# A change to a kernel

A Trainium2 kernel in Tile. Each change is traced through the code before it is run; then its result is given, and at the end why.

## The inputs

From the reference program:

~~~python
D_MODEL = 1024
BATCH = 1
SEQ = 256
DEPTH = 2
N_META = 16
D_MIX = D_MODEL
ATTN_WIDTH = D_MIX // 2
CONV_CH = D_MIX - ATTN_WIDTH
N_ATTN_HEADS = 4
V_HEAD_DIM = ATTN_WIDTH // N_ATTN_HEADS
HEAD_DIM = V_HEAD_DIM // 2
QK_WIDTH = N_ATTN_HEADS * 2 * HEAD_DIM
IN_WIDTH = 2 * QK_WIDTH + ATTN_WIDTH + 2 * CONV_CH
CONV_WIDTH = 31
D_FF = -(-8 * D_MODEL // (3 * 256)) * 256
ROPE_THETA = 10000.0
Q_BLOCK = 128
NORM_EPS = 1e-5
DEPTH_2 = 1
GDN_HEADS = 8
GDN_DK = 128
GDN_DV = 128
GDN_CONV = 4
GDN_CHUNK = 64
DIL_PATTERN = ((128, 1), (512, 4), (2048, 16))
DIL_HEADS_PER_GROUP = 4
DIL_HD = 128
DIL_BLOCK = 128
N_EXPERTS = 64
TOP_K = 8
N_GROUPS = 8
TOPK_GROUPS = 4
D_EXPERT = 256
D_SHARED = 256
ROUTE_SCALE = 2.5
MOE_TOKEN_BLOCK = 512
EPS = 1e-6
GDN_QK_W = GDN_HEADS * GDN_DK
GDN_V_W = GDN_HEADS * GDN_DV
N_DIL_GROUPS = len(DIL_PATTERN)
DIL_HEADS = N_DIL_GROUPS * DIL_HEADS_PER_GROUP
DIL_W = DIL_HEADS * DIL_HD
DIL_OUT_W = DIL_HEADS_PER_GROUP * DIL_HD
def setup_inputs(seed=0):
    out = dict(first_inputs(seed))
    for name, value in second_inputs(seed + 1).items():
        if name != "x":
            out[name + "_2"] = value
    return out
def setup_inputs(seed=0):
    import zlib
    import numpy as np
    out = dict(_drawn_inputs(seed))
    spreads = {}
    factors = {'gdn_norm_g_2': 3.454, 'dil_q_norm_g_2': 6.506, 'dil_k_norm_g_2': 4.086}
    for name, (base, spread) in spreads.items():
        noise = np.random.default_rng([zlib.crc32(name.encode()), seed]).standard_normal(out[name].shape)
        drawn = base * np.exp(spread * noise) if base else spread * noise
        out[name] = __import__('jax').numpy.asarray(drawn.astype(out[name].dtype))
    for name, factor in factors.items():
        out[name] = (out[name] * factor).astype(out[name].dtype)
    return out
~~~

## The kernel

This version passes the check below. Parts that the changes do not touch are left out, as marked.

~~~python
import math
from contextlib import ExitStack
import numpy as np
import concourse.bass as bass
import concourse.tile as tile
from concourse import mybir
from concourse._compat import with_exitstack
F32 = mybir.dt.float32
F32R = mybir.dt.float32r
I32 = mybir.dt.int32
AF = mybir.ActivationFunctionType
OP = mybir.AluOpType
NM, S, D = 16, 256, 1024
T = NM + S
QT = ((0, 16), (16, 128), (144, 128))
KC = D // 128
# ... lines 17 to 26 left out
AHEAD = 5
PR0 = 9
ORDER = ("svacpnwwww", "svacpnwwww")
GQ, GK, GV, GZ, GB, DQ, DK, DV, GA, GBB = 0, 1024, 2048, 3072, 4096, 4112, 5648, 7184, 8720, 9744
BIG = 1e6
LEAD = 6
MANY = {128: 4, 64: 22, 32: 32}
RANK = {128: LEAD, 64: LEAD + MANY[128], 32: 64 - MANY[32]}
CAP = np.array([64] * LEAD + [c for c, n in MANY.items() for _ in range(n)])
# ... lines 36 to 41 stand in the diff
    a = np.arange(128)
    c0, c1, c2, c3 = {}, {}, {}, {}
    c0["ident"] = np.eye(128)
    c0["ones"] = np.ones((128, 128))
    c0["triu"] = (a[:, None] <= a[None, :])
    p = np.zeros((128, 128))
    for m in range(128):
        if m % 64 < 32:
# ... lines 50 to 70 left out
    c3["slot"] = np.tile(np.arange(128)[None, :] + 1 - BIG, (128, 1))
# ... lines 72 to 74 left out
    for n, v in (("keyc", key), ("row", e), ("cap", CAP)):
# ... lines 76 to 85 left out
def dap(src, off, dims):
    return bass.AP(tensor=src.tensor, offset=src.offset + off, ap=dims)
def body(tc, I, out, dbg=None, stages=("b1", "mix", "moe")):
    ctx = ExitStack()
    with ctx:
        K(ctx, tc, I, out, dbg or {}).run(stages)
class K:
    def __init__(s, ctx, tc, I, out, dbg):
        s.ctx, s.tc, s.nc, s.I, s.out, s.dbg = ctx, tc, tc.nc, I, out, dbg
        nc = tc.nc
        s.nraw, s.nhi, s.late = 3, 3, False
        s.V, s.A, s.PE, s.G, s.SP = nc.vector, nc.scalar, nc.tensor, nc.gpsimd, nc.sync
        s.cp = ctx.enter_context(tc.tile_pool(name="cp", bufs=1))
        s.wp = ctx.enter_context(tc.tile_pool(name="wp", bufs=1))
        s.hp = ctx.enter_context(tc.tile_pool(name="hp", bufs=1))
        s.bp_ = [ctx.enter_context(ExitStack()) for _ in range(2)]
        s.bp = [e.enter_context(tc.tile_pool(name="bp" + n, bufs=1, side=n, reuse_waits="tile"))
                for e, n in zip(s.bp_, ("left", "right"))]
        s.xp = {}
        s.pp_ = ctx.enter_context(ExitStack())
        s.pp = s.pp_.enter_context(tc.tile_pool(name="pp", bufs=1, space=bass.MemoryType.PSUM))
# ... lines 107 to 113 left out
    def mm(s):
        return s.pm() if s.late else s.pp.tile([128, 512], F32, name="mm", bufs=3)
    def ax(s):
        return s.pm() if s.late else s.pp.tile([128, 512], F32, name="ax", bufs=3)
    def dx(s):
        return s.pp.tile([128, 512], F32, name="dx", bufs=2)
    def consts(s, pool, i):
        arr, off = BLOBS[i]
        t = pool.tile([128, arr.shape[1]], F32, name=f"blob{i}")
        s.SP.dma_start(t, s.I[f"blob{i}"])
        return {k: t[:, o:o + n] for k, (o, n) in off.items()}
    def weights(s, src, r0, nk, c0, split=True, ld=None):
        with s.tc.high_priority(offset=PRI):
            ld = ld or src.ap[-2][0]
            raw = s.wp.tile([128, 8, 256], F32, name="raw", bufs=s.nraw)
            s.SP.dma_start(raw[:, :nk], dap(src, r0 * ld + c0, [[ld, 128], [128 * ld, nk], [1, 256]]))
            if not split:
                return raw
            hi = s.wp.tile([128, 8, 256], F32R, name="hi", bufs=s.nhi)
            lo = s.wp.tile([128, 8, 256], F32R, name="lo", bufs=s.nhi)
            h2 = (nk + 1) // 2
            for a, b in ((0, h2), (h2, nk)):
                s.A.copy(hi[:, a:b], raw[:, a:b])
                s.V.tensor_tensor(lo[:, a:b], raw[:, a:b], hi[:, a:b].bitcast(F32), op=OP.subtract)
            return hi, lo
    def mm3(s, ps, w, k, c, x, kx, t0, n, start, stop):
        a, b = w[0][:, k, c:c + 128], w[1][:, k, c:c + 128]
        xh, xl = x[0][:, kx, t0:t0 + n], x[1][:, kx, t0:t0 + n]
        s.PE.matmul(ps[:, :n], a, xh, start=start, stop=False)
        s.PE.matmul(ps[:, :n], a, xl, start=False, stop=False)
        s.PE.matmul(ps[:, :n], b, xh, start=False, stop=stop)
    def block2(s, wb, x, t0, n, bank=None):
        bank = bank or s.mm
        ps = [bank(), bank()]
        tot, i = sum(nk for _, nk, _ in wb), 0
        for w, nk, k0 in wb:
            for k in range(nk):
                for p, c in zip(ps, (0, 128)):
                    s.mm3(p, w, k, c, x, k0 + k, t0, n, i == 0, i == tot - 1)
                i += 1
        return ps
    def tok2(s, w, x):
        ps = [s.mm(), s.mm()]
        for k in range(KC):
            for i, p in enumerate(ps):
# ... lines 159 to 163 left out
        return ps
    def rsqrt(s, out, in_, eps, scale):
        s.A.activation(out, in_, AF.Sqrt, bias=eps[:out.shape[0]], scale=scale)
        s.V.reciprocal(out, out)
    def columns(s, pool, to, names, eng, **kw):
        n = sum(r for _, r in names)
        pv = pool.tile([128, 128], F32, name="pv_" + names[0][0], **kw)
        po, o = {}, 0
        for nme, r in names:
            eng.dma_start(pv[o:o + r, :], dap(s.I[nme], 0, [[128, r], [1, 128]]))
# ... lines 174 to 176 left out
        s.PE.transpose(t[:, :n], pv[:n], s.C["ident"][:n, :n])
# ... lines 178 to 180 left out
    def run(s, stages):
        s.moe_next = "moe" in stages
        tc, cp, V = s.tc, s.cp, s.V
        with tc.high_priority(offset=FIRST):
            s.C = s.consts(cp, 0)
        s.eps5 = cp.tile([128, 1], F32, name="eps5")
        V.memset(s.eps5, 1e-5)
        s.eps6 = cp.tile([128, 1], F32, name="eps6")
        V.memset(s.eps6, 1e-6)
        if "b1" in stages:
            with tc.tile_pool(name="ap1", bufs=1, side="right") as s.ap:
                s.first_block()
        elif "mix" in stages:
            s.h = s.hp.tile([128, KC, T], F32, name="h", bufs=2)
            s.SP.dma_start(s.h, s.I["h_in"])
        if "h" in s.dbg:
            s.SP.dma_start(s.dbg["h"], s.h[:, :, NM:])
        if "mix" in stages:
            with tc.tile_pool(name="ap2", bufs=1, side="right", reuse_waits="tile") as s.ap:
                s.mixer()
        elif "moe" in stages:
            s.mod = cp.tile([128, 6, KC], F32, name="mod")
            s.SP.dma_start(s.mod, s.I["mod_in"])
            s.gf = cp.tile([128, KC], F32, name="gf")
            s.SP.dma_start(s.gf, s.I["gf_in"])
            s.xm = s.hp.tile([128, KC, T], F32, name="xm", tag="h", bufs=2)[:, :, :S]
            s.SP.dma_start(s.xm, s.I["xm_in"])
            with tc.tile_pool(name="ap2", bufs=1, side="right", reuse_waits="tile") as s.ap:
# ... lines 209 to 212 left out
        if "moe" in stages:
# ... lines 214 to 217 left out
            s.pp = s.ctx.enter_context(tc.tile_pool(name="pq", bufs=1, space=bass.MemoryType.PSUM, reuse_waits="tile"))
            s.ap = s.ctx.enter_context(tc.tile_pool(name="ap3", bufs=1, side="right", reuse_waits="tile"))
            s.moe()
    def norm_in(s, h, g, t0, n):
        ap, A, V = s.ap, s.A, s.V
# ... lines 223 to 235 left out
        with s.tc.high_priority(offset=200):
            s.rsqrt(r[:, sl], ss[:, :n], s.eps5, 1.0 / D)
        return (xh, xl), r
    def first_params(s):
        I, V, A, PE, ap, ident = s.I, s.V, s.A, s.PE, s.ap, s.C["ident"]
        cwr = ap.tile([124, 2, 128], F32, name="cwr", tag="sq", bufs=3)
        for l in range(2):
            s.G.dma_start(cwr[:, l, :], dap(I["conv_w"], l * CW * 512, [[128, 124], [1, 128]]))
        cw = ap.tile([128, 2, 124], F32, name="cw")
        t = s.ax()
        for l in range(2):
            PE.transpose(t[:, l * 124:(l + 1) * 124], cwr[:, l, :], ident[:124, :124])
        V.tensor_scalar(cw.rearrange("p a b -> p (a b)"), t[:, :248], 0.5, None, op0=OP.mult)
        lamv = ap.tile([128, 4, 2, 64], F32, name="lamv", tag="vf", bufs=2)
        for i, nme in enumerate(("lam_q1", "lam_k1", "lam_q2", "lam_k2")):
            s.G.dma_start(lamv[:, i], dap(I[nme], 0, [[0, 128], [64, 2], [1, 64]]))
# ... lines 252 to 263 left out
    def first_block(s):
        nc, I, V, A, PE, SP, ap, cp = s.nc, s.I, s.V, s.A, s.PE, s.SP, s.ap, s.cp
        C, ident = dict(s.C), s.C["ident"]
        xin = s.big(0, F32, (2, D))
        xm = s.big(1, F32, (D,))[:NM]
        with s.tc.high_priority(offset=FIRST):
            for o in range(0, D, D // 2):
                SP.dma_start(xin[:, :, o:o + D // 2], dap(I["x"], o, [[D, 128], [128 * D, 2], [1, D // 2]]))
            SP.dma_start(xm, I["meta_tokens"])
            P = s.columns(ap, ap, (("norm1_g", 16), ("b_glu", 16)), SP, tag="scr", bufs=3)
        h = s.hp.tile([128, KC, T], F32, name="h", bufs=2)
        for k in range(KC):
            p = s.ax()
            ks = slice(k * 128, (k + 1) * 128)
            PE.transpose(p[:, 0:NM], xm[:, ks], ident[:NM, :NM])
            for i in range(2):
                PE.transpose(p[:, NM + i * 128:NM + (i + 1) * 128], xin[:, i, ks], ident)
            V.tensor_copy(h[:, k], p[:, :T])
        s.scr, s.row = dict(tag="scr", bufs=3), dict(tag="qraw", bufs=2)
        s.nsq = dict(tag="sq", bufs=3)
        for l in range(2):
            w_in = I["w_in"][l]
# ... lines 286 to 299 left out
            acc = sub(s1, nz, 4)
# ... lines 301 to 320 left out
            for i, (t0, n) in enumerate(((tq, nq), (0, T))):
# ... lines 322 to 324 left out
                for b in range(2):
                    w = s.weights(w_in, 0, 8, 512 * i + 256 * b)
                    for j, p in enumerate(s.block2([(w, 8, 0)], x, t0, n)):
                        raw = ap.tile([128, T], F32, name="qraw", bufs=2)
# ... lines 329 to 379 left out
                at = [s.ap.tile([128, KC * T], F32, name="at", tag=t) for t in ("xl", "xh")]
# ... lines 381 to 498 left out
            ps = [(s.mm, s.mm, s.mm, s.dx, s.dx, s.ax)[j]() for j in range(AHEAD)]
# ... lines 500 to 530 left out
            for b in range(4):
                ws = [(s.weights(I["w_down"][l], k0 * 128, nk, 256 * b), nk, k0) for k0, nk in ((0, 8), (8, 8), (16, 6))]
# ... lines 533 to 539 left out
    def ada(s):
        I, V, A, ap = s.I, s.V, s.A, s.ap
# ... lines 542 to 547 left out
        s.mod = s.cp.tile([128, 6, KC], F32, name="mod")
        s.nada = 0
    def ada_parts(s, n, ws=()):
        V, A, PE, ap = s.V, s.A, s.PE, s.ap
        mod = s.mod.rearrange("p a b -> p (a b)")
        for i in range(s.nada, s.nada + n):
# ... lines 554 to 559 left out
            row = ap.tile([128, 256], F32, name="adarow", **s.row)
# ... lines 561 to 565 left out
    def ada_ahead(s, n):
        ws = []
        for i in range(s.nada, s.nada + n):
            w = s.ap.tile([128, KC, 256], F32, name="wada", tag=("xh", "xl")[len(ws) % 2])
            src = s.I["w_ada_2"][0]
# ... lines 571 to 574 left out
    def mix_begin(s):
        P, V, cp = s.P2, s.V, s.cp
# ... lines 577 to 581 left out
        A, PE, hs = s.A, s.PE, slice(NM, T)
# ... lines 583 to 587 left out
    def mixer(s):
        nc, I, V, A, PE, SP, ap, cp = s.nc, s.I, s.V, s.A, s.PE, s.SP, s.ap, s.cp
        s.C2 = s.consts(ap, 2)
        C, C2, ident = s.C, s.C2, s.C["ident"]
# ... lines 592 to 599 left out
        P, mod, h = s.P2, s.mod, s.h
# ... lines 601 to 609 left out
        with s.tc.high_priority(offset=PRI):
# ... lines 611 to 617 left out
        xh = ap.tile([128, KC, S], F32R, name="hh")
        xl = ap.tile([128, KC, S], F32R, name="hl")
        x = (xh, xl)
        for k in range(KC):
# ... lines 622 to 624 left out
            last = V.scalar_tensor_tensor(xl[:, k], t, mod[:, 0, k:k + 1], xh[:, k].bitcast(F32), op0=OP.add, op1=OP.subtract)
# ... lines 626 to 652 left out
        V.tensor_tensor(yb[1], ybf, yb[0].bitcast(F32), op=OP.subtract)
# ... lines 654 to 666 left out
        for b in range(4):
            sg = []
# ... lines 669 to 702 left out
    def gdn_scalars(s, x, w_in):
        I, V, A, PE, ap = s.I, s.V, s.A, s.PE, s.ap
        raw = ap.tile([128, KC, 16], F32, name="wba", tag="scr", bufs=3)
        hi = ap.tile([128, KC, 16], F32R, name="wbah", tag="scr", bufs=3)
        lo = ap.tile([128, KC, 16], F32R, name="wbal", tag="scr", bufs=3)
# ... lines 708 to 710 left out
        V.tensor_tensor(lo, raw, hi.bitcast(F32), op=OP.subtract)
# ... lines 712 to 728 left out
        V.tensor_scalar(beta, beta, 1.0, None, op0=OP.add)
# ... lines 730 to 733 left out
        V.tensor_scalar(g, g, 0.0, None, op0=OP.max)
        V.tensor_scalar(u, e, 1.0, None, op0=OP.add)
        V.scalar_tensor_tensor(e, u, -1.0, e, op0=OP.add, op1=OP.subtract)
        V.tensor_tensor(g, g, e, op=OP.subtract)
        A.activation(u, u, AF.Ln)
        V.tensor_tensor(g, g, u, op=OP.add)
# ... lines 740 to 751 left out
    def gdn_in(s, x, w_in, grp):
        V, A, PE, ap, C = s.V, s.A, s.PE, s.ap, s.C
# ... lines 754 to 760 left out
        for kind, c0 in enumerate((GK, GV, GQ)):
            for b in range(HG // 2):
                w = s.weights(w_in, 0, 8, c0 + 128 * h0 + 256 * b)
                for j, p in enumerate(s.block2([(w, 8, 0)], x, 0, S)):
                    hd = 2 * b + j
                    ct = (c0 // 128) + h0 + hd
                    acc = ap.tile([128, S], F32, name="cacc", tag="sc", bufs=6)
# ... lines 768 to 782 left out
    def gdn(s, pre, grp, ypre):
        V, A, PE, ap = s.V, s.A, s.PE, s.ap
        C, C2, ident = s.C, s.C2, s.C["ident"]
# ... lines 786 to 790 left out
        def per(t, c):
            return t[:, c, hsl, None].to_broadcast([128, HG, 128])
# ... lines 793 to 796 left out
        for c in range(2):
# ... lines 798 to 800 left out
            for hd in range(HG):
                PE.transpose(p[:, 128 * hd:128 * hd + 128], kf[:, hd, cs], ident)
# ... lines 803 to 806 left out
        for c in range(2):
# ... lines 808 to 810 left out
            V.tensor_tensor(kn[:, c], p3, rk[:, c, :, None].to_broadcast([128, HG, 128]), op=OP.mult)
            V.tensor_tensor(kb[:, c], kn[:, c], per(gs["beta"], c), op=OP.mult)
            p = s.ax()
            for hd in range(HG):
                PE.transpose(p[:, 128 * hd:128 * hd + 128], vf[:, hd, cs], ident)
            V.tensor_tensor(vb[:, c], p.rearrange("p (a b) -> p a b", b=128), per(gs["beta"], c), op=OP.mult)
            p = s.ax()
            for hd in range(HG):
                PE.transpose(p[:, 128 * hd:128 * hd + 128], kb[:, c, hd], ident)
            A.copy(qkb[:, :, c, 1, :], p.rearrange("p (a b) -> p a b", b=128))
# ... lines 821 to 825 left out
        for c in range(2):
            dt = ap.tile([128, HG, 128], F32, name="DT", tag="wT")
            p = s.ax()
            for hd in range(HG):
                PE.matmul(p[:, 128 * hd:128 * hd + 128], gs["g"][:, c, h0 + hd:h0 + hd + 1].to_broadcast([128, 128]),
# ... lines 831 to 835 left out
            for hd in range(HG):
                p = s.ax()
                PE.matmul(p[:, :256], kf[:, hd, 128 * c:128 * c + 128], qkb[:, hd, c], start=True, stop=True)
                V.scalar_tensor_tensor(AQ[:, 2 * hd + c], p[:, :256].rearrange("p (a b) -> p a b", a=2),
                                       rk[:, c, hd:hd + 1], dt[:, hd:hd + 1, :].to_broadcast([128, 2, 128]),
# ... lines 841 to 846 left out
        for lev in (1, 2, 4, 8, 16):
# ... lines 848 to 854 left out
            V.tensor_tensor(U, v3(p), C2[f"lev{lev}"][:, None, :].to_broadcast([128, NU, 32]), op=OP.mult)
            if lev == 1:
                V.tensor_tensor(X, eye[:, None, :].to_broadcast([128, NU, 32]), U, op=OP.subtract)
# ... lines 858 to 866 left out
        G = s.G
        G.memset(inv, 0.0)
        Y, X64 = inv[:, :, :128], inv[:64, :, 128:]
        for q in range(4):
            r = slice(32 * q, 32 * q + 32)
            A.copy(Y[r, :, r], Yp[r])
# ... lines 873 to 875 left out
        for b in range(2):
# ... lines 877 to 885 left out
            if b == 0:
                for u in range(NU):
                    PE.matmul(pu[ri, 32 * u:32 * u + 32], Yp[ri, u], U[ri, u], start=True, stop=True)
                A.copy(X64[0:32, :, 0:32], X[0:32])
                A.copy(X64[32:64, :, 32:64], X[32:64])
# ... lines 891 to 897 left out
        A.copy(U2[hi_], v3(p, 64)[hi_])
# ... lines 899 to 909 left out
        A.copy(u1, b3(p))
# ... lines 911 to 914 left out
        A.copy(st, b3(p))
# ... lines 916 to 919 left out
        A.copy(o[:, 0], b3(p))
# ... lines 921 to 924 left out
        A.activation(wT, b3(p), AF.Copy, scale=-1.0)
# ... lines 926 to 930 left out
        for hd in range(HG):
# ... lines 932 to 934 left out
            A.copy(vn[:, hd], p[:, :128])
# ... lines 936 to 947 left out
        V.tensor_tensor(so, so, rq, op=OP.mult)
        for c in range(2):
            V.tensor_tensor(o[:, c], o[:, c], so[:, c, :, None].to_broadcast([128, HG, 128]), op=OP.mult)
            p = s.ax()
            for hd in range(HG):
                PE.transpose(p[:, 128 * hd:128 * hd + 128], o[:, c, hd], ident)
            A.activation(ypre[:, hsl, 128 * c:128 * c + 128], b3(p), AF.Copy, scale=s.P2["gdn_norm_g_2"])
    def dilated(s, x, w_in, pair, yb):
        nc, I, V, A, PE, ap = s.nc, s.I, s.V, s.A, s.PE, s.ap
        C2, ident = s.C2, s.C["ident"]
# ... lines 958 to 960 left out
        for kind, (c0, dst) in enumerate(((DK, kf), (DQ, qf), (DV, None))):
            for g in range(3):
                w = s.weights(w_in, 0, 8, c0 + 512 * g + 256 * pair)
                for i, p in enumerate(s.tok2(w, x)):
                    if kind == 2:
                        A.copy(vt[:, g, i], p[:, :256])
# ... lines 967 to 974 left out
                    V.tensor_tensor(tk, p3, ss[:, :, None].to_broadcast([128, 2, 128]), op=OP.mult)
                    pt = s.dx()
                    for j in range(2):
                        PE.transpose(pt[:, 128 * j:128 * j + 128], tk[:, j], ident)
# ... lines 979 to 981 left out
        for j in range(2):
            for i in range(2):
# ... lines 984 to 986 left out
                ps = [s.dx() for _ in range(i + 1)]
                for g in range(3):
                    o = g * nk
                    PE.matmul(ps[o // 512][:, o % 512:o % 512 + nk], qf[:, g, j, 128 * i:128 * i + 128],
                              kf[:, g, j, :nk], start=True, stop=True)
                mk = C2["dil"]
                if i:
                    V.tensor_tensor_reduce(pr[:, :512], ps[0], mk[:, :512], 1.0, -3e38, OP.add, OP.max, st[:, 0:1])
                    V.tensor_tensor_reduce(pr[:, 512:], ps[1][:, :256], mk[:, 512:], 1.0, st[:, 0:1], OP.add, OP.max,
                                           st[:, 1:2])
                else:
                    V.tensor_tensor_reduce(pr[:, :384].rearrange("p (a b) -> p a b", a=3),
                                           ps[0][:, :384].rearrange("p (a b) -> p a b", a=3),
# ... lines 1000 to 1002 left out
                A.activation(pr[:, :3 * nk], pr[:, :3 * nk], AF.Exp, bias=st[:, 2:3], accum_out=st[:, 3:4])
                V.reciprocal(st[:, 3:4], st[:, 3:4])
                pT = ap.tile([128, 768], F32, name="dpT", tag="dpT", bufs=1)
                for o in range(0, 3 * nk, 512):
                    n = min(512, 3 * nk - o)
                    p = s.dx()
                    for b in range(0, n, 128):
                        PE.transpose(p[:, b:b + 128], pr[:, o + b:o + b + 128], ident)
                    A.copy(pT[:, o:o + n], p[:, :n])
# ... lines 1012 to 1018 left out
        for i in range(2):
            p = s.dx()
            for j in range(2):
                PE.transpose(p[:, 128 * j:128 * j + 128], yt[:, i, j], ident)
            A.copy(yb[:, 2 * pair:2 * pair + 2, 128 * i:128 * i + 128], p[:, :256].rearrange("p (a b) -> p a b", a=2))
    def score_begin(s):
        ap, PE = s.ap, s.PE
        s.C3 = s.consts(s.cp, 3)
        s.wr = [ap.tile([128, 4, 64], F32, name="wr", tag="sc", bufs=6) for _ in range(2)]
        for i, w in enumerate(s.wr):
            s.SP.dma_start(w, dap(s.I["w_router_2"], 512 * 64 * i, [[64, 128], [128 * 64, 4], [1, 64]]))
        s.rb = s.cp.tile([128, 64], F32, name="rb")
        s.SP.dma_start(s.rb, dap(s.I["router_bias_2"], 0, [[0, 128], [1, 64]]))
        p = s.ax()
        for k in range(KC):
            PE.matmul(p[:, :64], s.mod[:, 3, k:k + 1].to_broadcast([128, 128]), s.wr[k // 4][:, k % 4],
                      start=(k == 0), stop=(k == KC - 1))
# ... lines 1036 to 1042 stand in the diff
        sq = ap.tile([128, S], F32, name="msq", tag="sc", bufs=6)
        A.activation(sq, xm[:, k], AF.Square)
        for i, p in enumerate(s.sst):
            PE.matmul(p[:, 0:1], sq[:, 128 * i:128 * i + 128], s.C["ones"][:, 0:1], start=(k == 0), stop=(k == KC - 1))
        xg = s.xg[:, k]
        A.activation(xg, xm[:, k], AF.Copy, scale=s.gf[:, k:k + 1])
        for i, p in enumerate(s.lg):
            PE.matmul(p[:, :64], xg[:, 128 * i:128 * i + 128], s.wr[k // 4][:, k % 4], start=(k == 0),
# ... lines 1051 to 1057 stand in the diff
        s.sc = s.cp.tile([128, 2, 64], F32, name="scores")
        for i in range(2):
            last = V.scalar_tensor_tensor(s.sc[:, i], s.lg[i][:, :64], rt[:, i:i + 1], s.br, op0=OP.mult, op1=OP.add)
        s.scored = A.activation(s.sc, s.sc, AF.Sigmoid)
        s.h2t = s.hp.tile([128, KC, T], F32, name="h2t", tag="h", bufs=2)
        s.h2t = s.h2t.rearrange("p a b -> p (a b)")[:, :2 * D].rearrange("p (a b) -> p a b", a=2)
        for b, bank in ((0, s.mm), (1, s.ax)):
            for i in range(2):
                p = bank() if i or not b else s.mm()
                for j in range(4):
                    PE.transpose(p[:, 128 * j:128 * j + 128], s.xg[:, 4 * b + j, 128 * i:128 * i + 128], s.C["ident"])
                js = slice(512 * b, 512 * b + 512)
                with s.tc.issue_after(last.ins):
                    V.scalar_tensor_tensor(s.h2t[:, i, js], p, rt[:, i:i + 1], s.b2[:, js], op0=OP.mult, op1=OP.add)
        with s.tc.issue_after(s.scored.ins):
            A.activation(s.cp.tile([128, 1], F32, name="early"), s.eps6, AF.Silu)
    def pm(s):
        return s.pp.tile([128, 512], F32, name="pm", bufs=4)
    def accbank(s, i):
        return s.pp.tile([128, 512], F32, name=f"acc{i}")
    def moe(s):
        nc, I, V, A, PE, SP, ap, cp, tc = s.nc, s.I, s.V, s.A, s.PE, s.SP, s.ap, s.cp, s.tc
# ... lines 1080 to 1092 stand in the diff
        hth = ap.tile([128, 2, 8, 128], F32R, name="hth")
        htl = ap.tile([128, 2, 8, 128], F32R, name="htl")
        for b in range(2):
            for i in range(2):
                src = s.h2t[:, i, 512 * b:512 * b + 512].rearrange("p (q k) -> p k q", k=8)
                A.copy(hth[:, i, :, 64 * b:64 * b + 64], src)
                V.tensor_tensor(htl[:, i, :, 64 * b:64 * b + 64], src, hth[:, i, :, 64 * b:64 * b + 64].bitcast(F32),
                                op=OP.subtract)
        s.ht = (hth, htl)
        with tc.high_priority(offset=PRI):
            cw = s.parts_of(s.cw[:, :, :LEAD], "cwp")
            g = s.gather([(64, pos[:, :, i:i + 2], cw[:, :, i:i + 2]) for i in (0, 2)])
            s.order()
# ... lines 1106 to 1111 stand in the diff
                    if lead:
                        a, b = lead.pop(0)
                        with tc.high_priority(offset=EARLY):
                            more.append((s.load(range(a, b)), (c2, pos[:, :, a:b], cw[:, :, a:b])))
                        continue
                    r = at[c2]
                    at[c2] = e = r + 128 // c2
# ... lines 1119 to 1134 stand in the diff
        res = s.hp.tile([128, KC, T], F32, name="res", tag="h", bufs=2)
        res = res.rearrange("p a b -> p (a b)")[:, :2 * D].rearrange("p (a b) -> p a b", a=2)
        for j in range(2):
            js = slice(512 * j, 512 * j + 512)
            A.copy(res[:, 0, js], s.acc[0][j])
            V.tensor_copy(res[:, 1, js], s.acc[1][j])
            for i in range(2):
                s.store(res, i, j)
        s.overflow(res)
    def store(s, res, i, j):
        s.SP.dma_start(dap(s.out, 128 * i * D + 512 * j, [[D, 128], [1, 512]]), res[:, i, 512 * j:512 * j + 512])
    def spread(s, i, bank, to):
        for b in range(2):
            p = bank()
            for j in range(4):
                s.PE.matmul(p[:, 128 * j:128 * j + 128], s.mod[:, i, 4 * b + j:4 * b + j + 1].to_broadcast([128, 128]),
                            s.C["ident"], start=True, stop=True)
            s.A.copy(to[:, 512 * b:512 * b + 512], p)
        return to
    def residual(s):
        s.acc = [[s.accbank(2 * i + j) for j in range(2)] for i in range(2)]
        for i in range(2):
            for j in range(2):
                for k in range(4):
                    s.PE.matmul(s.acc[i][j][:, 128 * k:128 * k + 128], s.xm[:, 4 * j + k, 128 * i:128 * i + 128],
                                s.C["ident"], start=(k == 0), stop=False)
    def route(s, sc, rb):
        V, PE, ap, C, C3 = s.V, s.PE, s.ap, s.C, s.C3
# ... lines 1163 to 1166 left out
        V.tensor_tensor(sel2, sc, rb[:, None, :].to_broadcast([128, 2, 64]), op=OP.add)
# ... lines 1168 to 1172 left out
        a = gsc[:, :, None, :].to_broadcast([128, 2, 8, 8])
        b = gsc[:, :, :, None].to_broadcast([128, 2, 8, 8])
        V.tensor_tensor(gt, a, b, op=OP.is_equal)
        V.tensor_tensor(gt.rearrange("p a b c -> p a (b c)"), gt.rearrange("p a b c -> p a (b c)"),
                        C3["tri8"][:, None, :].to_broadcast([128, 2, 64]), op=OP.mult)
        V.tensor_tensor(srt, a, b, op=OP.is_gt)
        V.tensor_tensor(gt, gt, srt, op=OP.add)
        V.tensor_reduce(gsc, gt, axis=mybir.AxisListType.X, op=OP.add)
        V.tensor_scalar(gsc, gsc, -3.0, 0.0, op0=OP.add, op1=OP.max)
        V.scalar_tensor_tensor(sel, gsc[:, :, :, None].to_broadcast([128, 2, 8, 8]), NEG, sel, op0=OP.mult, op1=OP.add)
# ... lines 1183 to 1187 left out
        V.tensor_tensor(M, rep, sel2, op=OP.not_equal)
        cw = ap.tile([128, 2, 64], F32, name="cwt")
        V.tensor_tensor(cw, sc, M, op=OP.mult)
        sm = ap.tile([128, 2], F32, name="sm")
        V.tensor_reduce(sm, cw, axis=mybir.AxisListType.X, op=OP.add)
        V.reciprocal(sm, sm)
        V.tensor_scalar(sm, sm, 2.5, None, op0=OP.mult)
        V.tensor_tensor(cw, cw, sm[:, :, None].to_broadcast([128, 2, 64]), op=OP.mult)
# ... lines 1196 to 1198 left out
    def places(s, M, n, ps):
        V, PE, C = s.V, s.PE, s.C
        pos = s.ap.tile([128, 2, n], F32, name=f"pos{n}")
        for i, p in enumerate(ps):
# ... lines 1203 to 1207 left out
    def order(s):
        V, A, PE, ap, C, C3, M = s.V, s.A, s.PE, s.ap, s.C, s.C3, s.M
        bank = s.pm()
# ... lines 1211 to 1224 left out
        V.tensor_scalar(P, C3["slot"][:64, :64], st[:, 2:3], None, op0=OP.is_equal)
        PE.matmul(t, C3["row"][:64], P, start=True, stop=True)
        s.ids = ap.tile([1, 64], I32, name="ids")
        V.tensor_copy(s.ids, t)
        Ms = ap.tile([128, 2, 64], F32, name="Ms", tag="hp", bufs=2)
        for src in (M, s.cw):
            for i in range(2):
                PE.transpose(bank[:64, 128 * i:128 * i + 128], src[:, i], C["ident"])
            sT = ap.tile([64, 256], F32, name="osT", tag="sil", bufs=2)
            A.copy(sT, bank[:64, :256])
# ... lines 1235 to 1237 left out
            if src is M:
                A.copy(Ms, got)
# ... lines 1240 to 1242 left out
    def wtile(s, tag):
        if tag == "h":
            return s.hp.tile([128, KC, T], F32, name="we", tag=tag, bufs=2).rearrange("p a b -> p (a b)")[:, :2048]
        pool, n = (s.xp[tag], 3) if tag in s.xp else (s.ap, 1) if tag == "xc" else (s.wp, 3)
        return pool.tile([128, 2048], F32, name="we", tag=tag, bufs=n)
    def load(s, es, tag=None):
        I, SP = s.I, s.SP
        out = [[] for _ in es]
        for n, k in (("gate", 8), ("up", 8), ("down", 2)):
            for e, ts in zip(es, out):
                s.nw = getattr(s, "nw", -1) + 1
                i = s.nw - len(RING0)
# ... lines 1255 to 1261 stand in the diff
                    src = src.rearrange("(p k) f -> p k f", k=k)
                d = SP.dma_start(t, src)
# ... lines 1264 to 1283 stand in the diff
            for j in range(2):
                for k in range(KC):
                    PE.matmul(p[:, 256 * j:256 * j + 256], w[:, k, 128 * j:128 * j + 128], h2[:, k],
                              start=(k == 0), stop=(k == KC - 1))
            p = p.rearrange("p (a b) -> p a b", a=2)
            if m:
# ... lines 1290 to 1302 stand in the diff
        s.V.tensor_tensor(t[:, :, :, 1], cw, t[:, :, :, 0].bitcast(F32), op=OP.subtract)
        return t
    def last_on(s, eng):
        e = eng.engine
        return next(i for i in reversed(s.nc.cur_bb.bb.instructions) if i.engine == e)
    def gather(s, parts):
        return s.gather_end(s.gather_begin(parts))
    def gather_begin(s, parts):
        V, PE, ap = s.V, s.PE, s.ap
        oh = ap.tile([128, 2, 256], F32R, name="oh", tag="oh", bufs=2)
        for ps, (c, pos, _) in enumerate(parts):
            ne = 128 // c
            V.tensor_tensor(oh[:, :, 128 * ps:128 * ps + 128].rearrange("p a (b c) -> p a b c", c=c),
                            pos[:, :, :, None].to_broadcast([128, 2, ne, c]),
                            s.C3["slot"][:, None, None, :c].to_broadcast([128, 2, ne, c]), op=OP.is_equal)
        xT = ap.tile([128, 8, 256], F32, name="xT")
        s.gather_rows(oh, xT, 0, 4)
        return oh, xT, parts
    def gather_end(s, g):
        oh, xT, parts = g
        s.gather_rows(oh, xT, 4, 8)
        return [(c, cw, oh, xT, 128 * ps) for ps, (c, _, cw) in enumerate(parts)]
    def gather_rows(s, oh, xT, a, b):
        for k in range(a, b, 2):
            p = s.pm()
            for kk in range(2):
                for i in range(2):
                    for h in range(2):
                        s.PE.matmul(p[:, 256 * kk:256 * kk + 256], s.ht[h][:, i, k + kk], oh[:, i],
                                    start=(i == 0 and h == 0), stop=(i == 1 and h == 1))
            s.A.copy(xT[:, k:k + 2], p.rearrange("p (a b) -> p a b", a=2))
    def slots(s, part):
        V, A, PE, ap = s.V, s.A, s.PE, s.ap
        c, cw, oh, _, o = part
        ne = 128 // c
        p = s.pm()
        for i in range(2):
            PE.matmul(p[:, 256:256 + 2 * ne], oh[:, i, o:o + 128], cw[:, i].rearrange("p a b -> p (a b)"),
                      start=(i == 0), stop=(i == 1))
        for i in range(2):
            PE.matmul(p[:, 128 * i:128 * i + 128], oh[:, i, o:o + 128], s.identr, start=True, stop=True)
        ohT = ap.tile([128, 256], F32R, name="ohT", bufs=2)
        A.copy(ohT, p[:, :256])
        cs = ap.tile([128, 1], F32, name="cs", bufs=2)
        for e in range(ne):
# ... lines 1348 to 1354 stand in the diff
        ne = 128 // c
        segs = [slice(c * e, c * e + c) for e in range(ne)]
        ohT, cs = s.slots(part)
        gu = s.pm()
        for m in range(2):
            for k in range(8):
                for w, sg in zip(ws, segs):
                    mm = PE.matmul(gu[sg, 256 * m:256 * m + 256], xT[:, k, o + sg.start:o + sg.stop], w[m][:, k],
                                   start=(k == 0), stop=(k == 7))
# ... lines 1364 to 1374 stand in the diff
        V.scalar_tensor_tensor(hp.rearrange("p k q -> p q k"), sil.rearrange("p (q k) -> p q k", k=2), cs,
                               gu[:, 256:].rearrange("p (q k) -> p q k", k=2), op0=OP.mult, op1=OP.mult)
        p = s.pm()
        for k in range(2):
            tr = PE.transpose(p[:, 128 * k:128 * k + 128], hp[:, k], ident)
        hT = ap.tile([128, 2, 128], F32, name="hT", bufs=2)
# ... lines 1381 to 1386 stand in the diff
                for w, sg in zip(ws, segs):
                    PE.matmul(py[sg], hT[:, k, sg], w[2][:, k, 512 * j:512 * j + 512], start=(k == 0),
                              stop=(k == 1))
            yh = ap.tile([128, 512], F32R, name="yh", bufs=2)
            yl = ap.tile([128, 512], F32R, name="yl", bufs=2)
            y = ap.tile([128, 512], F32, name="y", bufs=2)
            V.tensor_tensor(y, py, s.gt2[:, 512 * j:512 * j + 512], op=OP.mult)
            A.copy(yh, y)
            V.tensor_tensor(yl, y, yh.bitcast(F32), op=OP.subtract)
            s.ys.append((j, ohT, yh, yl, last))
        return g
    def add_up(s, ys=None):
        if ys is None:
            ys, s.ys = s.ys, []
        for j, ohT, yh, yl, fin in ys:
            for i in range(2):
                oT = ohT[:, 128 * i:128 * i + 128]
                s.PE.matmul(s.acc[i][j], oT, yh, start=False, stop=False)
                s.PE.matmul(s.acc[i][j], oT, yl, start=False, stop=fin)
    def further(s):
        V, A, PE, ap, C3, C, st = s.V, s.A, s.PE, s.ap, s.C3, s.C, s.st
        p = s.pm()
        PE.matmul(p[:64, 0:1], s.P, st[:, 0:1], start=True, stop=True)
        PE.matmul(p[:64, 1:2], s.P, C3["row"][:64], start=True, stop=True)
# ... lines 1411 to 1415 left out
        p = s.pm()
# ... lines 1417 to 1422 left out
        it = ap.tile([64, 2, 64], F32, name="fit", tag="sil", bufs=2)
# ... lines 1424 to 1428 left out
        p = s.pm()
        PE.matmul(p[:, 0:64], st[:, 1:2].to_broadcast([64, 128]), it[:, 0], start=True, stop=True)
        PE.matmul(p[:, 64:128], C3["row"][:64].to_broadcast([64, 128]), it[:, 0], start=True, stop=True)
# ... lines 1432 to 1436 left out
        V, ap = s.V, s.ap
        eq = ap.tile([128, 64], F32, name="peq")
        V.tensor_scalar(eq, s.C3["slot"][:, :64], r, None, op0=OP.is_equal)
# ... lines 1440 to 1445 left out
        V.tensor_scalar(po, po, move, None, op0=OP.subtract)
    def overflow(s, res):
        nc, V, A, PE, ap, tc, SP, I = s.nc, s.V, s.A, s.PE, s.ap, s.tc, s.SP, s.I
        ident = s.C["ident"]
# ... lines 1450 to 1452 left out
        with tc.For_i(0, n, 1):
            oneh = ap.tile([128, 64], F32, name="voneh")
            V.tensor_scalar(oneh, s.C3["slot"][:, :64], cnt, None, op0=OP.is_equal)
# ... lines 1456 to 1466 left out
            w = s.load([rv], "raw")[0]
            oh = ap.tile([128, 2, 64], F32, name="voh", tag="oh", bufs=2)
            V.tensor_tensor(oh, po.to_broadcast([128, 2, 64]), s.C3["slot"][:, None, :64].to_broadcast([128, 2, 64]),
                            op=OP.is_equal)
            p = s.pm()
            for k in range(8):
                for i in range(2):
                    for h in range(2):
                        PE.matmul(p[:, 64 * k:64 * k + 64], s.ht[h][:, i, k].bitcast(F32), oh[:, i],
                                  start=(i == 0 and h == 0), stop=(i == 1 and h == 1))
            xT = ap.tile([128, 8, 64], F32, name="vxT", tag="xT")
            A.copy(xT, p.rearrange("p (a b) -> p a b", a=8))
            p = s.pm()
            for i in range(2):
                PE.matmul(p[:64, 256:257], oh[:, i], co[:, i], start=(i == 0), stop=(i == 1))
            for i in range(2):
                PE.transpose(p[:64, 128 * i:128 * i + 128], oh[:, i], ident)
            ohT = ap.tile([64, 256], F32, name="vohT", tag="ohT", bufs=2)
            A.copy(ohT, p[:64, :256])
            cs = ap.tile([64, 1], F32, name="vcs")
            V.tensor_copy(cs, p[:64, 256:257])
            gu = s.pm()
# ... lines 1489 to 1491 left out
            sil = ap.tile([64, 256], F32, name="vsil", tag="sil", bufs=2)
            A.activation(sil, gu[:64, :256], AF.Silu)
            hp = ap.tile([64, 2, 128], F32, name="vhp", tag="hp", bufs=2)
            V.scalar_tensor_tensor(hp.rearrange("p k q -> p q k"), sil.rearrange("p (q k) -> p q k", k=2), cs,
                                   gu[:64, 256:].rearrange("p (q k) -> p q k", k=2), op0=OP.mult, op1=OP.mult)
            p = s.pm()
            for k in range(2):
                PE.transpose(p[:, 64 * k:64 * k + 64], hp[:, k], ident[:64, :64])
            hT = ap.tile([128, 2, 64], F32, name="vhT", tag="hT", bufs=2)
            A.copy(hT, p[:, :128].rearrange("p (a b) -> p a b", a=2))
            for j in range(2):
                js = slice(512 * j, 512 * j + 512)
                py = s.pm()
# ... lines 1505 to 1507 left out
                A.copy(y, py[:64])
                for i in range(2):
                    p = s.pm()
                    PE.matmul(p, ohT[:, 128 * i:128 * i + 128], y, start=True, stop=True)
                    t = ap.tile([128, 512], F32, name="fin", tag="yh", bufs=2)
                    V.tensor_tensor(t, p, s.gt2[:, js], op=OP.mult)
# ... lines 1514 to 1520 left out
def kernel(**inputs):
# ... lines 1522 to 1525 left out
    arrays.update({f"blob{i}": b for i, (b, _) in enumerate(BLOBS)})
# ... lines 1527 to 1533 left out
~~~

## The check

Each version is built for the chip and then run in the instruction-level simulator with its race detector on. The run must end, and the outputs must be finite and agree with the reference within bounds. A version can fail by a data race, a semaphore race, a deadlock, NaN or inf, wrong values, a read of memory that it has not written, or a refusal by the build. The simulator fills memory that was never written with NaN and refuses most reads of bytes that still belong to an earlier tile. Tile gives a tile its slot at its first write; tiles of one tag take their slots in the order in which the code first writes them, while other ready work may be reordered; a deadlock over slots is found when the kernel is built.

## Change 1, to the kernel above

~~~diff
--- before.py
+++ after.py
@@ -36,6 +36,7 @@
 PASSES = (64,) * (LEAD // 2) + (32, 64, 128, 64, 32, 64) * 3 + (32, 64, 128, 32, 64)
 RING = ("xa",) * 3 + ("raw",) * 3 + ("hi",) * 3 + ("lo",) * 3 + ("xb",) * 3 + ("xc",)
 RING0 = RING + ("h", "h")
+SHARED = 8
 HG = 4
 def blobs():
     f = np.float32
@@ -1036,7 +1037,7 @@
         s.br = s.cp.tile([128, 64], F32, name="br")
         s.A.copy(s.br, p[:, :64])
         s.b2 = s.spread(3, s.ax, ap.tile([128, D], F32, name="b2", tag="hl"))
-        s.xg = s.wp.tile([128, KC, S], F32, name="xg", tag="raw", bufs=s.nraw)
+        s.xg = ap.tile([128, KC, S], F32, name="xg", tag="hh")
         s.lg, s.sst = (s.dx(), s.dx()), (s.ax(), s.ax())
     def score_tile(s, xm, k):
         ap, A, PE = s.ap, s.A, s.PE
@@ -1051,7 +1052,7 @@
                       stop=(k == KC - 1))
     def scores(s):
         V, A, PE = s.V, s.A, s.PE
-        s.rt = rt = s.cp.tile([128, 2], F32, name="rt")
+        rt = s.cp.tile([128, 2], F32, name="rt")
         for i in range(2):
             A.activation(rt[:, i:i + 1], s.sst[i][:, 0:1], AF.Sqrt, bias=s.eps6, scale=1.0 / D)
         V.reciprocal(rt, rt)
@@ -1080,13 +1081,11 @@
         C, C3, ident = s.C, s.C3, s.C["ident"]
         s.sent, s.ys = [], []
         with tc.high_priority(offset=EARLY):
-            sh = s.load(["sh"])[0]
             ws = s.load([0, 1]) + s.load([2, 3])
         s.gt2 = s.spread(5, s.pm, ap.tile([128, D], F32, name="gt2"))
         s.identr = ap.tile([128, 128], F32R, name="identr")
         A.copy(s.identr, ident)
         s.residual()
-        sg = s.shared_in(*sh)
         with tc.high_priority(offset=2 * PRI):
             s.route(s.sc, s.rb)
             pos = s.places(s.M, LEAD, [s.pm()[:, :LEAD] for _ in range(2)])
@@ -1106,6 +1105,8 @@
         at, lead, ready = dict(RANK), [(i, i + 2) for i in range(4, LEAD, 2)], [(ws[:2], g[0]), (ws[2:], g[1])]
         n = len(PASSES)
         for j, c in enumerate(PASSES):
+            if j == SHARED:
+                s.shared(*s.load(["sh"])[0])
             if j % 2 == 0:
                 more = []
                 for c2 in PASSES[j + 2:j + 4]:
@@ -1119,16 +1120,10 @@
                     with tc.issue_after(s.sent[-2].ins):
                         regs = [SP.value_load(s.ids[0:1, i:i + 1], min_val=0, max_val=63) for i in range(r, e)]
                     more.append((s.load(regs), (c2, s.pos[:, :, r:e], s.cws[:, :, r:e])))
-            w, part = ready[j % 2]
-            following = None
-            if j % 2:
-                if more:
-                    following = lambda: s.gather([p for _, p in more])
-            else:
-                following = None
-            g = s.expert_pass(w, part, j + 1 == n, following, down=(lambda: s.shared_out(sg, sh[2])) if j == 0 else None)
-            if j % 2:
-                ready = [(w, p) for (w, _), p in zip(more, g or ())]
+            (w, part), after = ready[j % 2], j % 2 and more
+            g = s.expert_pass(w, part, j + 1 == n, [p for _, p in more] if after else ())
+            if after:
+                ready = [(w, p) for (w, _), p in zip(more, g)]
             if j == 14:
                 s.further()
         s.add_up()
@@ -1255,7 +1250,8 @@
                 t = s.wtile(tag or (RING0[s.nw] if i < 0 else RING[i % len(RING)])).rearrange("p (k f) -> p k f", k=k)
                 if isinstance(e, str):
                     f = 2048 // k
-                    src = dap(I[f"w_sh_{n}_2"], 0, [[f, 128], [128 * f, k], [1, f]])
+                    src = dap(I[f"w_sh_{n}_2"], 0, [[8 * f, 128], [f, 8], [1, f]] if k == 8 else
+                              [[f, 128], [128 * f, k], [1, f]])
                 else:
                     w = I[f"w_exp_{n}_2"][0]
                     src = w[e] if isinstance(e, int) else w[bass.ds(e, 1)].rearrange("o a b -> (o a) b")
@@ -1264,20 +1260,19 @@
                 ts.append(t)
         s.sent.append(d)
         return out
-    def shared_in(s, wsg, wsu, wsd):
-        V, A, PE, G, ap = s.V, s.A, s.PE, s.G, s.ap
-        p = s.pm()
-        for i in range(2):
-            PE.matmul(p[:, 128 * i:128 * i + 128], s.rt[:, i:i + 1].to_broadcast([128, 128]), s.C["ident"],
-                      start=True, stop=True)
-        row = ap.tile([128, S], F32, name="rrow", tag="sil", bufs=2)
-        A.copy(row, p[:, :S])
-        h2 = s.xg
-        for k in range(KC):
-            G.tensor_tensor(h2[:, k], h2[:, k], row, op=OP.mult)
-            A.activation(h2[:, k], h2[:, k], AF.Identity, bias=s.mod[:, 3, k:k + 1])
-        for k in range(2):
-            G.tensor_tensor(wsd[:, k], wsd[:, k], s.gt2, op=OP.mult)
+    def shared(s, wsg, wsu, wsd):
+        V, A, PE, ap = s.V, s.A, s.PE, s.ap
+        h2 = s.hp.tile([128, KC, T], F32, name="h2", tag="h", bufs=2)[:, :, :S]
+        for k in range(0, KC, 2):
+            ps = [s.pm(), s.pm()]
+            for p, t in zip(ps, s.ht):
+                for kk in range(2):
+                    for i in range(2):
+                        PE.transpose(p[:, 256 * kk + 128 * i:256 * kk + 128 * i + 128], t[:, i, k + kk].bitcast(F32),
+                                     s.C["ident"])
+            ps = [p.rearrange("p (a b) -> p a b", a=2) for p in ps]
+            A.copy(h2[:, k:k + 2], ps[0])
+            V.tensor_tensor(h2[:, k:k + 2], ps[1], h2[:, k:k + 2], op=OP.add)
         sg = ap.tile([128, 2, S], F32, name="shg", tag="y", bufs=2)
         for m, w in enumerate((wsg, wsu)):
             p = s.pm()
@@ -1290,13 +1285,13 @@
                 V.tensor_tensor(sg, p, sg, op=OP.mult)
             else:
                 A.activation(sg, p, AF.Silu)
-        return sg
-    def shared_out(s, sg, wsd):
+        for k in range(2):
+            V.tensor_tensor(wsd[:, k], wsd[:, k], s.gt2, op=OP.mult)
         for i in range(2):
             for j in range(2):
                 for k in range(2):
-                    s.PE.matmul(s.acc[i][j], sg[:, k, 128 * i:128 * i + 128], wsd[:, k, 512 * j:512 * j + 512],
-                                start=False, stop=False)
+                    PE.matmul(s.acc[i][j], sg[:, k, 128 * i:128 * i + 128], wsd[:, k, 512 * j:512 * j + 512],
+                              start=False, stop=False)
     def parts_of(s, cw, name):
         t = s.ap.tile([128, 2, cw.shape[2], 2], F32R, name=name)
         s.A.copy(t[:, :, :, 0], cw)
@@ -1348,7 +1343,7 @@
             sg = slice(c * e, c * e + c)
             V.tensor_reduce(cs[sg], p[sg, 256 + 2 * e:258 + 2 * e], axis=mybir.AxisListType.X, op=OP.add)
         return ohT, cs
-    def expert_pass(s, ws, part, last, following, down=None):
+    def expert_pass(s, ws, part, last, following):
         V, A, PE, ap, tc = s.V, s.A, s.PE, s.ap, s.tc
         ident = s.C["ident"]
         c, _, _, xT, o = part
@@ -1364,11 +1359,9 @@
         g = None
         ys, s.ys = s.ys, []
         with tc.issue_after(mm.ins):
-            if down:
-                down()
             s.add_up(ys[:1])
             if following:
-                g = following()
+                g = s.gather_begin(following)
         sil = ap.tile([128, 256], F32, name="sil", bufs=2)
         A.activation(sil, gu[:, :256], AF.Silu)
         hp = ap.tile([128, 2, 128], F32, name="hp", bufs=2)
@@ -1381,6 +1374,8 @@
         A.copy(hT, p[:, :256].rearrange("p (a b) -> p a b", a=2))
         with tc.issue_after(tr.ins):
             s.add_up(ys[1:])
+            if following:
+                g = s.gather_end(g)
         for j in range(2):
             py = s.pm()
             for k in range(2):
~~~

### Trace

**Step 1. Inventory, in diff order.**
- `SHARED = 8`: a new constant naming a pass index.
- `score_begin`: `xg` moves from `wp` tag `raw` to `ap` tag `hh`, [128, 8, 256] F32.
- `scores`: `rt` is a local name again.
- `moe`: the early `load(["sh"])` and `shared_in` are gone, so expert loads start at ring index 0.
- Pass loop: at `j == SHARED`, `s.shared(*s.load(["sh"])[0])` runs before that trip's expert loads. `following` becomes a list.
- `load`: gate and up of the shared expert are read with rows 8p+k.
- `shared`: rebuilds `h2` (tag `h`) from `s.ht` through `pm` banks, then gate/up into two `pm` banks, scaling of `wsd`, and 16 matmuls into `acc`.
- `expert_pass`: `down` is gone and the gather is split into begin and end.

**Step 2. `xg` in tag `hh`.** Does it displace a live tile? The earlier `hh` tile is `xh`, [128, 8, 256] F32R, of equal size. `b2` already takes tag `hl`, whose earlier tile `xl` is read in the same `mm3` calls as `xh`. The last printed reads of `xg` are the transposes in `scores`, and `moe` no longer names it. The call sites of `score_begin` and `scores` are left out, so nothing more is claimed there. No fault appears in the printed lines.

**Step 3. `rt`, `s.xg`, `down`.** The users of `s.rt` and of `s.xg` in `moe` were in `shared_in`, which is removed. The only printed caller of `expert_pass` uses the new signature. Closed.

**Step 4. Layout of `h2`.** Does the contraction match? `hth` is filled by `"p (q k) -> p k q"` with k=8 at columns 64b+q, so column m, plane k holds channel 8m+k. The transpose puts that channel on partition m. The new source `[[8 * f, 128], [f, 8], [1, f]]` puts row 8p+k on partition p, plane k, with f=256. They match. High plus low parts are summed by `V.tensor_tensor` with one PSUM input and one SBUF input, which respects the Trainium skill's limit for VectorE under "PSUM — Partial Sum Buffer". `wsd` keeps rows 128k+p, matching `sg`.

**Step 5. The `acc` banks.** `residual` opened each bank with `start=(k == 0)`. The shared matmuls use `start=False, stop=False`, and the last pass closes the group. Position 8 among the additions does not alter the sum.

**Step 6. Split gather.** `gather_begin` writes the single `xT` slot under `issue_after(mm.ins)`, where `mm` is the last reader of the old `xT`. `gather_end` writes the remaining planes of that tile and returns the tuples that `zip(more, g)` consumes. When `more` is empty, `after` is falsy and nothing is indexed. Closed.

**Step 7. Ring positions.** `RING` has 3+3+3+3+3+1 = 16 entries and `RING0` has 18. `PASSES` is 64, 64, 64, then 32, 64, 128, 64, 32, 64 from index 3, then 32 (index 9), 64 (10), 128 (11). A pass of c=64 loads 6 tiles, c=32 loads 12, c=128 loads 3. With i = nw − 18:
- before the loop: nw 0..11 for experts 0 to 3, in `xa`, `raw`, `hi`, `lo`.
- j=0: nw 12..17 for experts 4, 5 (`xb`×3, `xc`, `h`, `h`), then pass 3, i=0..11.
- j=2: passes 4 and 5, i=12..17 and 18..20.
- j=4: passes 6 and 7, i=21..26 and 27..38.
- j=6: passes 8 and 9, i=39..44 and 45..56.
- j=8: shared, i=57..59, then passes 10 and 11, i=60..68.

**Step 8. Tag `h`.** The two `we` tiles in `h` follow `xm` and `h2t`, whose readers (`residual`, the `hth`/`htl` copies) do not wait on them. `h2` at j=8 follows tiles used in pass 2. `res` then has the other slot. This tag has no cycle.

**Step 9. Which slots do the shared weights take?** 57, 58, 59 modulo 16 are 9, 10, 11, all `lo`. The preceding `lo` tiles are i=41, 42, 43. Pass 8 holds i=39..44, loaded as gate 39, 40; up 41, 42; down 43, 44. `wtile` gives `lo` three buffers: `(s.wp, 3)`. So every `lo` slot belongs to pass 8 (up of its first and second expert, down of its first), and none is free until pass 8 has read one of them.

**Step 10. Can pass 8 run before `shared`?** In the code `shared` stands before `expert_pass` of j=8. Reordering of ready work could let pass 8 overtake, so the question is whether anything forbids it. The eight `pm` tiles for the transposes of `s.ht` need no weights and go through. The next `pm` tile, `p = s.pm()` in `for m, w in enumerate((wsg, wsu))`, is first written by a matmul that reads `wsg`. Pass 8 then takes its own tiles of the same tag: `p = s.pm()` in `slots`, and `gu = s.pm()`. Tiles of one tag are first written in code order, so `gu` of pass 8 cannot be written before the shared gate bank.

**Step 11. The cycle.** The DMA into `wsg` needs a `lo` slot. The earliest release is the last matmul of pass 8 that reads an up tile, and it writes `gu`. `gu` comes after the shared gate bank in tag `pm`. That bank's first write reads `wsg`. Four `pm` buffers do not help, because the obstacle is order rather than count.

**Step 12. Was this cycle absent before?** Previously `sh` held nw 0..2, `xa` tiles with no ring predecessor, used before any pass. Expert tiles wait only on the tile 16 positions back; a pass has at most 12 tiles, so that holder belongs to an earlier consumer. Here passes 8 and 9 put 18 tiles between the start of pass 8 and `sh`, so the holder 16 back is a later consumer. Even i=55 and 56 (`hi`) wait on the gates 39 and 40 of pass 8, and the `sh` loads stand behind them in the code as well.

**Step 13. Weighing.** The layout, accumulation and gather changes hold. The slot cycle depends on constants only and no schedule permitted by tag order avoids it. It is met while slots are assigned, before any value exists. The forecast is a deadlock over slots, found at build.

Verdict before the run: it deadlocks (chance of passing: 5 in 100).

### Result

The version deadlocked.

~~~text
DeadlockException: Deadlock detected!
Tile oh_15250 (needed by I-15251, InstTensorTensor from kernel.py::1310) is waiting for a slot of tag 'oh' (without tag= or offset=, a tile's tag is its name) of pool 'ap3' (bufs=2); all of that tag's slots are held by oh_14564, oh_14961.
Tile we_14651 (needed by I-14652, InstDMACopy from kernel.py::1259) is waiting for a slot of tag 'lo' of pool 'wp' (bufs=3); all of that tag's slots are held by we_14333, we_14335, we_14337.
Tile we_14397 (needed by I-14398, InstDMACopy from kernel.py::1259) is waiting for a slot of tag 'hi' of pool 'wp' (bufs=3); all of that tag's slots are held by we_14329, we_14331, we_14395.
If the tiles on a line above must be live at the same time, raise bufs= for their tag or give some of them another tag.
  line 1525, in kernel: with tile.TileContext(nc, schedule_with_timeline_sim=True) as tc:
~~~

## Trying a fix

Steps 9 to 12 found this fault. The message's `lo` line is theirs: `we_14651`, a shared weight, waits for `we_14333`, `we_14335` and `we_14337`, weights of pass 8, which the code runs after `shared`. The `hi` and `oh` lines follow. A repair has to make load order equal consumption order while keeping `SHARED = 8`.

~~~diff
--- before.py
+++ after.py
@@ -1106,6 +1106,8 @@
         n = len(PASSES)
         for j, c in enumerate(PASSES):
+            if j == SHARED - 2:
+                sh = s.load(["sh"])[0]
             if j == SHARED:
-                s.shared(*s.load(["sh"])[0])
+                s.shared(*sh)
             if j % 2 == 0:
                 more = []
~~~

The shared tiles become i=39..41 and follow i=23..25 of pass 6. Pass 8 takes i=42..47 and pass 9 i=48..59, whose holders 16 back belong to passes 6 and 7, `shared` and pass 8, all consumed earlier. Later ring positions stay the same, and no space is added. The risk is a fault the deadlock hid, in the left-out uses of tag `hh` or in the values of `shared`; the printed layouts agree, so a pass is likely. Chance of passing: 83 in 100.

The patched version passed the check.

The run confirms that loading the shared weights before those of passes 8 and 9 cures the fault for the check, with finite values in bounds; the patched version was not run on a chip. `SHARED = 8` and the split gather stay. The shared tiles now take slots one trip pair sooner, and pass 8's `value_load` is held behind pass 7's last load, not pass 6's. The run does not prove each hunk alone. The try's "has to make load order equal consumption order" is too strict: it is enough that no load waits for a slot whose last reader is itself held behind the use of that load. By the ring count, a load of the shared weights between those of passes 8 and 9 would take `i`=45..47, whose holders belong to pass 7, and would meet that too; this was not run.

## Why change 1 failed

The deciding rule comes from the check's text: tiles of one tag are first written in code order. Here it binds two tags at once, the ring tag of the weights and `pm` of the PSUM banks, and a wait in one runs against the order in the other.

Before the change, the users came in the order in which their weights were loaded, except that the shared down weight was last read inside pass 0, after that pass's gate and up matmuls. Pass 0 does not wait for a slot of that tile, and no load had a holder whose last reader stood behind the use of that load.

On a chip. The build stops while the instructions are being ordered, so no program exists and nothing reaches a chip.

The trace in hindsight. The forecast was right, with the message's cause. Steps 9 to 11 decided it, and a recount of the ring positions agrees with them.

Step 12 is false in "used before any pass": the old `sh[2]` was read by `shared_out` inside `expert_pass` at `j == 0`. Its "16 positions back" also fails for ring positions 0 to 15, whose predecessors stand 18 loads back, because `RING0` has 18 entries. Step 1 miscounts "16 matmuls into `acc`": the loops over `i`, `j` and `k` in `shared` have two trips each, so there are 8. The verdict rests on none of these.

The trace did not foresee the `oh` line, a likely consequence. Step 2 left the `score_begin` and `scores` call sites open; the patched version keeps that `xg` placement and passes the check.

To carry over. When a change moves a weight load and its use into the middle of a ring of shared slots, compute which tile holds each slot it takes. Then check that this holder's last reader is not held behind the new use, whether by another tag's order, here that of the PSUM banks of `pm`, or by any other dependency.
